# A change to a kernel

A Trainium2 kernel in Tile for eight cores. Each change is traced through the code before it is run; then its result is given, and at the end why.

## The inputs

From the reference program:

~~~python
D_MODEL = 2048
BATCH = 1
SEQ = 256
DEPTH = 1
CONV_CH = D_MODEL // 2
CONV_K = 31
HEAD_DIM = 128
HEADS_PER_GROUP = 4
DILATED_GROUPS = ((128, 1), (512, 4), (2048, 16))
N_GROUPS = len(DILATED_GROUPS)
N_ATTN_HEADS = HEADS_PER_GROUP * N_GROUPS
ATTN_WIDTH = N_ATTN_HEADS * HEAD_DIM
ATTN_OUT_WIDTH = HEADS_PER_GROUP * HEAD_DIM
BAND_BLOCK = 128
OFF_Q = 2 * CONV_CH
OFF_K = OFF_Q + ATTN_WIDTH
OFF_V = OFF_K + ATTN_WIDTH
OFF_G = OFF_V + ATTN_WIDTH
IN_COLS = OFF_G + 2 * D_MODEL
PEER_HEADS = 8
PEER_NKEYS = 128
PEER_EXPERTS = PEER_NKEYS * PEER_NKEYS
PEER_TOPK = 16
PEER_QDIM = 256
PEER_HALF = PEER_QDIM // 2
PEER_CHUNK = 128
EPS = 1e-6
kernel_name = "hybrid_conv_dilatedattn_peer_adaln"
_drawn_inputs = setup_float32
def setup_float32(seed: int = 0) -> dict:
    key = jax.random.key(0)
    ks = jax.random.split(key, 24)
    D, L = D_MODEL, DEPTH
    nrm = lambda k, shape, s: jax.random.normal(k, shape, jnp.float32) * s
    return {
        "x": nrm(ks[0], (BATCH, SEQ, D), 1.0),
        "c": nrm(ks[1], (BATCH, D), 1.0),
        "norm1_g": 1.0 + nrm(ks[2], (L, D), 0.02),
        "norm2_g": 1.0 + nrm(ks[3], (L, D), 0.02),
        "w_ada": nrm(ks[4], (L, D, 6 * D), 0.5 * D ** -0.5),
        "b_ada": nrm(ks[5], (L, 6 * D), 0.01),
        "w_in": nrm(ks[6], (L, D, IN_COLS), D ** -0.5),
        "conv_dw": nrm(ks[7], (L, CONV_K, CONV_CH), CONV_K ** -0.5),
        "conv_db": nrm(ks[8], (L, CONV_CH), 0.01),
        "conv_ln_g": 1.0 + nrm(ks[9], (L, CONV_CH), 0.02),
        "conv_ln_b": nrm(ks[10], (L, CONV_CH), 0.01),
        "w_conv_out": nrm(ks[11], (L, CONV_CH, D), CONV_CH ** -0.5),
        "b_conv_out": nrm(ks[12], (L, D), 0.01),
        "q_norm_g": 1.0 + nrm(ks[13], (L, N_ATTN_HEADS, HEAD_DIM), 0.02),
        "k_norm_g": 1.0 + nrm(ks[14], (L, N_ATTN_HEADS, HEAD_DIM), 0.02),
        "w_attn_o": nrm(ks[15], (L, ATTN_OUT_WIDTH, D), ATTN_OUT_WIDTH ** -0.5),
        "w_out": nrm(ks[16], (L, D, D), D ** -0.5),
        "peer_w_q": nrm(ks[17], (L, D, PEER_HEADS * PEER_QDIM), D ** -0.5),
        "peer_sub_keys": nrm(ks[18], (L, PEER_HEADS, 2, PEER_NKEYS, PEER_HALF), PEER_HALF ** -0.5),
        "peer_w_up": nrm(ks[19], (L, PEER_EXPERTS, D), D ** -0.5),
        "peer_w_down": nrm(ks[20], (L, PEER_EXPERTS, D), PEER_HEADS ** -0.5),
    }
def setup_float32(seed=0):
    import zlib
    import numpy as np
    out = dict(_drawn_inputs(seed))
    spreads = {}
    factors = {'norm1_g': 8.0,
     'norm2_g': 22.509,
     'b_ada': 6.273,
     'conv_db': 35.296,
     'conv_ln_g': 25.219,
     'conv_ln_b': 52.955,
     'b_conv_out': 37.258,
     'q_norm_g': 8.0,
     'k_norm_g': 8.0}
    for name, (base, spread) in spreads.items():
        noise = np.random.default_rng([zlib.crc32(name.encode()), seed]).standard_normal(out[name].shape)
        drawn = base * np.exp(spread * noise) if base else spread * noise
        out[name] = __import__('jax').numpy.asarray(drawn.astype(out[name].dtype))
    for name, factor in factors.items():
        out[name] = (out[name] * factor).astype(out[name].dtype)
    return out
def setup_inputs():
    return {k: jnp.asarray(v).astype(jnp.bfloat16) for k, v in setup_float32(0).items()}
~~~

## The kernel

This version passes the check below. Parts that the changes do not touch are left out, as marked.

~~~python
import contextlib
import concourse.bass as bass
from concourse import mybir
from concourse.masks import make_identity
G8 = [list(range(8))]
E8 = ("core_a", "core_b", "hbm")
F32 = mybir.dt.float32
F16 = mybir.dt.float16
BF = mybir.dt.bfloat16
I32 = mybir.dt.int32
U32 = mybir.dt.uint32
A = mybir.ActivationFunctionType
O = mybir.AluOpType
AX = mybir.AxisListType
EPS = 1e-6
DEPTH = 4
OFF_Q, OFF_K, OFF_V, OFF_G = 2048, 3584, 5120, 6656
def input_shard_spec():
    return {
        "norm2_g": (None, E8),
        "conv_dw": (None, None, E8),
        "conv_db": (None, E8),
# ... lines 23 to 32 left out
    }
def exchange(tc, items):
    with tc.collective(replica_groups=G8, shared_outs=[it[0] for it in items], sems=len(items)) as cc:
        incs = []
        for sem, (o, i, kind, pat) in zip(cc.sems, items):
            incs.append(cc.remote_dma_broadcast_einops(o, i, remote_sem=sem, **{kind: pat}))
        return [cc.wait_inc(sem, inc, acquire=[it[0]]) for sem, inc, it in zip(cc.sems, incs, items)]
def kernel(tc, ins, outs):
    nc = tc.nc
    ET = mybir.EngineType
    with tc.manual_schedule(engines={ET.PE, ET.DVE, ET.Activation}):
        _body(tc, ins, outs)
def _body(tc, ins, outs):
    nc = tc.nc
    V, S, P, T = nc.vector, nc.scalar, nc.gpsimd, nc.tensor
    flight, holds = [], []
    def behind(i, other, why):
        tc.add_manual_dep(i.ins, other.ins.name, mybir.DependencyInfo(mybir.DependencyClass.Sync, mybir.DependencyReason.DATA), reason=why)
    depth = [DEPTH]
    def load(out, in_):
        i = nc.sync.dma_start(out=out, in_=in_)
        if len(flight) >= depth[0]:
            behind(i, flight[-depth[0]], "load depth")
        while holds:
            behind(i, holds.pop(), "exchange first")
        flight.append(i)
    def rsqrt(o, x_, tmp, n):
        V.tensor_single_scalar(tmp[:, 0:n].bitcast(I32), x_.bitcast(I32), 1, op=O.arith_shift_right)
        V.tensor_scalar(o.bitcast(I32), tmp[:, 0:n].bitcast(I32), -1.0, 1597463007.0, op0=O.mult, op1=O.add)
        for _ in range(2):
            V.tensor_tensor(tmp[:, 0:n], o, o, op=O.mult)
            V.scalar_tensor_tensor(tmp[:, 0:n], tmp[:, 0:n], -0.5, x_, op0=O.mult, op1=O.mult)
            V.scalar_tensor_tensor(o, tmp[:, 0:n], 1.5, o, op0=O.add, op1=O.mult)
# ... lines 66 to 70 left out
    with contextlib.ExitStack() as es:
        cst = es.enter_context(tc.sbuf_pool(name="cst", bufs=1))
        big = es.enter_context(tc.sbuf_pool(name="big", bufs=1))
        upp = es.enter_context(tc.sbuf_pool(name="upp", bufs=1))
        act = es.enter_context(tc.sbuf_pool(name="act", bufs=1))
        sm = es.enter_context(tc.sbuf_pool(name="sm", bufs=1))
        ps = es.enter_context(tc.psum_pool(name="ps", bufs=1))
        K = 1024
        def pa(name, bufs=4):
            return ps.tile([128, 512], F32, name=name, tag="a", bufs=bufs)
        def ptr(name, dt=F16):
            return ps.tile([128, 1024], dt, name=name, tag="t", bufs=2)
        def pss(name, shape=(128, 512), dt=F32):
            return ps.tile(list(shape), dt, name=name, tag="s", bufs=2)
        cT = cst.tile([128, 16], BF, name="cT")
        nc.sync.dma_start(out=cT[:], in_=ins["c"][0].rearrange("(p j) -> p j", p=128))
        xv = ins["x"][0].rearrange("(a p) d -> p a d", p=128)
        x = act.tile([128, 2, 2048], BF, name="x", offset=0)
        wada = ins["w_ada"][0].rearrange("(p j) n -> p j n", p=128)
        ada = [upp.tile([128, 16, 256], BF, name=f"ada{c}", offset=c * 8 * K) for c in range(6)]
        def load_ada(c):
            for h in range(4):
                load(ada[c][:, h * 4:h * 4 + 4], wada[:, h * 4:h * 4 + 4, bass.ds(pid * 256 + c * 2048, 256)])
        for a_ in range(2):
# ... lines 95 to 97 left out
        vecA = cst.tile([16, 128], BF, name="vecA")
        sdma(out=vecA[:], in_=ins["norm1_g"][0].rearrange("(j p) -> j p", p=128))
        bad = cst.tile([6, 256], BF, name="bad")
# ... lines 101 to 103 left out
        win = ins["w_in"][0].rearrange("(k p) n -> p k n", p=128)
        def load_w(dst, col, w=256, step=4):
            for h in range(0, 16, step):
                load(dst[:, h:h + step], win[:, h:h + step, bass.ds(col, w)])
        wg = big.tile([128, 2, 16, 128], BF, name="wg", offset=0)
        wqk = big.tile([128, 16, 512], BF, name="wqk", offset=8 * K)
        wv = big.tile([128, 16, 256], BF, name="wv", offset=24 * K)
        wgt = big.tile([128, 2, 16, 256], BF, name="wgt", offset=32 * K)
# ... lines 112 to 114 left out
        vec = cst.tile([42, 128], BF, name="vec")
# ... lines 116 to 123 left out
        skey = sm.tile([128, 2, 128], BF, name="skey")
# ... lines 125 to 130 left out
        wao = big.tile([128, 4, 256], BF, name="wao", offset=60 * K)
        load(wao[:], ins["w_attn_o"][0].rearrange("(r p) n -> p r n", p=128))
        wco = big.tile([128, 8, 256], BF, name="wco", offset=56 * K)
        for h in range(2):
            load(wco[:, h * 4:h * 4 + 4], ins["w_conv_out"][0].rearrange("(r p) n -> p r n", p=128)[:, h * 4:h * 4 + 4])
        xo = sm.tile([128, 2, 256], BF, name="xo")
# ... lines 137 to 140 left out
        wo = big.tile([128, 16, 256], BF, name="wo", offset=48 * K)
        for h in range(4):
            load(wo[:, h * 4:h * 4 + 4], ins["w_out"][0].rearrange("(k p) n -> p k n", p=128)[:, h * 4:h * 4 + 4])
        wq = sm.tile([128, 16, 256], BF, name="wq")
        for h in range(4):
            load(wq[:, h * 4:h * 4 + 4], ins["peer_w_q"][0].rearrange("(p k) n -> p k n", p=128)[:, h * 4:h * 4 + 4])
        id32 = cst.tile([128, 128], F32, name="id32")
        make_identity(nc, id32[:])
        iota = cst.tile([128, 128], F16, name="iota")
        P.iota(iota[:], pattern=[[1, 128]], base=0, channel_multiplier=0, allow_small_or_imprecise_dtypes=True)
        dist = act.tile([128, 512], I32, name="dist", offset=24 * K)
        P.iota(dist[:].rearrange("p (a b) -> p a b", a=2), pattern=[[128, 2], [-1, 256]], base=0, channel_multiplier=1)
        id16 = cst.tile([128, 128], F16, name="id16")
        V.tensor_copy(id16[:], id32[:])
        idb = cst.tile([128, 128], BF, name="idb")
        V.tensor_copy(idb[:], id32[:])
        ones = cst.tile([128, 128], F32, name="ones")
        V.memset(ones[:], 1.0)
        wrm = cst.tile([128, 512], BF, name="wrm")
        V.memset(wrm[:], 0.5)
        def warm(n):
            pw = pa("pw")
            for _ in range(n):
                T.matmul(pw[:], idb[:], wrm[:], start=True, stop=True)
        u = sm.tile([128, 286], F16, name="u")
        V.memset(u[:, 0:30], 0.0)
        th = sm.tile([128, 16], F32, name="th")
        S.activation(th[:], cT[:], A.Tanh, scale=0.5)
        sc_ = sm.tile([128, 16], F32, name="sc_")
        V.scalar_tensor_tensor(sc_[:], th[:], 1.0, cT[:], op0=O.add, op1=O.mult)
        sil = cst.tile([128, 16, 2], F16, name="sil")
        V.tensor_scalar(sil[:, :, 0], sc_[:], 0.5, None, op0=O.mult)
        V.scalar_tensor_tensor(sil[:, :, 1], sc_[:], 0.5, sil[:, :, 0], op0=O.mult, op1=O.subtract)
        xss = sm.tile([128, 2, 2], F32, name="xss")
        xn = act.tile([128, 2, 2048], F16, name="xn", offset=8 * K)
        xsc = act.tile([128, 2, 1024], F32, name="xsc", offset=16 * K)
        for a_ in range(2):
# ... lines 178 to 180 left out
        xr = sm.tile([128, 2], F32, name="xr")
        xs1 = sm.tile([128, 2], F32, name="xs1")
        rtmp = sm.tile([128, 8], F32, name="rtmp")
# ... lines 184 to 186 left out
        for a_ in range(2):
# ... lines 188 to 190 left out
        for ct in range(2):
            T.transpose(vpa[:, 64 + 6 * ct:70 + 6 * ct], bad[:, ct * 128:(ct + 1) * 128], idb[0:6, 0:6])
        vTA = cst.tile([128, 28], F32, name="vTA")
# ... lines 194 to 197 left out
        mod = cst.tile([128, 6, 2], F32, name="mod")
        def gemv(chs, name):
            n = len(chs)
            gp = pss(name)
            for i, c in enumerate(chs):
                for j in range(16):
                    for ct in range(2):
                        T.matmul(gp[:, (i * 2 + ct) * 2:(i * 2 + ct) * 2 + 2], ada[c][:, j, ct * 128:(ct + 1) * 128],
                                 sil[:, j, :], start=(i == 0 and j == 0 and ct == 0), stop=(j == 15), skip_group_check=True)
            gv = gp[:, 0:4 * n].rearrange("p (c t) -> p c t", t=2)
            c0 = chs[0]
            mv = mod[:, c0:c0 + n, :].rearrange("p a b -> p (a b)")
            V.tensor_copy(mv, gv[:, :, 0])
            V.tensor_tensor(mv, mv, gv[:, :, 1], op=O.add)
            V.tensor_tensor(mod[:, c0:c0 + n, :], mod[:, c0:c0 + n, :], bada[:, c0:c0 + n, :], op=O.add)
        gemv([0, 1], "gp1")
        xT = []
        for q in range(4):
            pt = ps.tile([128, 4, 256], F16, name=f"xT{q}", tag="a", bufs=4)
# ... lines 217 to 220 left out
        m1r = sm.tile([128, 8, 4], F32, name="m1r")
        exchange(tc, [(m1r[:], mod[:, 0:2, :].rearrange("p a b -> p (a b)"), "repeat", "R p f -> S p R f")])
        a1 = sm.tile([128, 16], F32, name="a1")
# ... lines 224 to 226 left out
        hT = act.tile([128, 16, 256], F16, name="hT", offset=16 * K)
# ... lines 228 to 234 left out
        vT = cst.tile([128, 42], F32, name="vT")
        qkg = cst.tile([128, 2], F32, name="qkg")
        lnh = cst.tile([128, 2], F32, name="lnh")
        skT = cst.tile([128, 2, 128], BF, name="skT")
        dg = upp.tile([128, 31, 128], BF, name="dg", offset=48 * K)
        def columns():
            vps = ptr("vps", BF)
            T.transpose(vps[:, 0:42], vec[:], idb[0:42, 0:42])
            V.tensor_copy(vT[:], vps[:, 0:42])
            V.scalar_tensor_tensor(qkg[:], vT[:, 38:40], 128.0 ** -0.5, vT[:, 40:42], op0=O.mult, op1=O.mult)
            V.tensor_scalar(lnh[:], vT[:, 32:34], 0.5, None, op0=O.mult)
            for k in range(31):
                P.tensor_scalar(dg[:, k, :], idb[:], vT[:, k:k + 1], 0.5, op0=O.mult, op1=O.mult)
        msk = act.tile([128, 3, 512], F32, name="msk", offset=26 * K)
        dtmp = act.tile([128, 512], I32, name="dtmp", offset=32 * K)
# ... lines 250 to 255 left out
        bias = upp.tile([128, 2, 256], F32, name="bias", offset=62 * K)
        V.tensor_scalar(bias[:].rearrange("p a b -> p (a b)"), msk[:, bass.ds(grp, 1), :].rearrange("p a b -> p (a b)"),
                        1e30, -1e30, op0=O.mult, op1=O.add)
        qss = sm.tile([128, 2, 4], F32, name="qss")
        qn = upp.tile([128, 2, 512], F16, name="qn", offset=56 * K)
        vv = sm.tile([128, 2, 256], F16, name="vv")
        sq_ = sm.tile([128, 2, 128], F32, name="sq_")
        qr = sm.tile([128, 2, 4], F32, name="qr")
        pqk = []
        for a_ in range(2):
            pqk.append(pa(f"pqk{a_}"))
        for a_ in range(2):
# ... lines 268 to 274 left out
        for a_ in range(2):
# ... lines 276 to 278 left out
        for a_ in range(2):
# ... lines 280 to 291 left out
        pg = pa("pg")
        def glu(i):
            for k in range(16):
                T.matmul(pg[:, i * 256:(i + 1) * 256], wg[:, i, k, :], hT[:, k, :], start=(k == 0), stop=(k == 15))
        glu(0)
        glu(1)
        tg = sm.tile([128, 256], F32, name="tg")
        S.activation(tg[:], pg[:, 256:512], A.Tanh, scale=0.5)
        qkT = act.tile([128, 4, 256], F16, name="qkT", offset=32 * K)
        ptq = [ptr("ptq0"), ptr("ptq1")]
        for a_ in range(2):
# ... lines 303 to 308 left out
        md = sm.tile([128, 8], F32, name="md")
        mdv = md[:].rearrange("p (a j t) -> p a j t", a=2, j=2)
        nm = sm.tile([128, 4], F32, name="nm")
        sb_ = act.tile([128, 4, 256], F32, name="sb_", offset=28 * K)
        pr = upp.tile([128, 4, 256], F16, name="pr", offset=58 * K)
        prT = upp.tile([128, 4, 256], F16, name="prT", offset=60 * K)
        def score(ix):
            a_, j = ix // 2, ix % 2
            p_ = pss(f"psc{ix}")
            T.matmul(p_[:, 0:256], qkT[:, j, a_ * 128:(a_ + 1) * 128], qkT[:, 2 + j, :], start=True, stop=True)
            V.tensor_tensor(sb_[:, ix, :], p_[:, 0:256], bias[:, a_, :], op=O.add)
            V.reduce_max(mdv[:, a_, j, 0:1], sb_[:, ix, :], axis=AX.X)
            V.tensor_scalar(nm[:, ix:ix + 1], mdv[:, a_, j, 0:1], -1.0, None, op0=O.mult)
            S.activation(pr[:, ix, :], sb_[:, ix, :], A.Exp, bias=nm[:, ix:ix + 1], accum_out=mdv[:, a_, j, 1:2])
        def probT(ix):
            a_ = ix // 2
            pt = ptr(f"ptp{ix}")
            for kk in range(a_ + 1):
                T.transpose(pt[:, kk * 128:(kk + 1) * 128], pr[:, ix, kk * 128:(kk + 1) * 128], id16[:])
            S.copy(prT[:, ix, 0:(a_ + 1) * 128], pt[:, 0:(a_ + 1) * 128])
        def attnv(ix):
            a_, j = ix // 2, ix % 2
            for kk in range(a_ + 1):
                T.matmul(po[:, ix * 128:(ix + 1) * 128], prT[:, ix, kk * 128:(kk + 1) * 128], vv[:, kk, j * 128:(j + 1) * 128],
                         start=(kk == 0), stop=(kk == a_))
        tgt = act.tile([128, 4, 256], F32, name="tgt", offset=24 * K)
        pgt = [pa("pgt0"), None]
        def gate(i, ct):
            for k in range(16):
                T.matmul(pgt[i][:, ct * 256:(ct + 1) * 256], wgt[:, i, k, ct * 128:(ct + 1) * 128], hT[:, k, :],
                         start=(k == 0), stop=(k == 15))
        pc = pa("pc")
        def conv(k0, k1):
            for k in range(k0, k1):
                T.matmul(pc[:, 0:256], dg[:, k, :], u[:, k:k + 256], start=(k == 0), stop=(k == 30))
# ... lines 344 to 348 left out
        mdr = sm.tile([128, 8, 8], F32, name="mdr")
        exchange(tc, [(mdr[:], md[:], "repeat", "R p f -> S p R f")])
        conv(16, 31)
        cv = big.tile([128, 2, 256], F32, name="cv", offset=0)
# ... lines 353 to 358 left out
        cst_s = big.tile([1, 512], F32, name="cst_s", offset=2 * K)
        V.tensor_copy(cst_s[:], pst[:])
        str_ = big.tile([8, 512], F32, name="str_", offset=4 * K)
# ... lines 362 to 369 left out
        M = sm.tile([128, 2, 4], F32, name="M")
        V.tensor_tensor(M[:], m6[:, 0, :, :, 0], m6[:, 1, :, :, 0], op=O.max)
        V.tensor_tensor(M[:], M[:], m6[:, 2, :, :, 0], op=O.max)
        ex = sm.tile([128, 3, 2, 4], F32, name="ex")
# ... lines 374 to 376 left out
        zs = sm.tile([128, 3, 2, 4], F32, name="zs")
        for g in range(3):
            V.tensor_tensor(zs[:, g], ex[:, g], m6[:, g, :, :, 1], op=O.mult)
        zz = sm.tile([128, 2, 4], F32, name="zz")
# ... lines 381 to 383 left out
        fo = sm.tile([128, 4], F32, name="fo")
        V.tensor_tensor(fo[:], ex[:].rearrange("p g b c -> p (g b) c")[:, bass.ds(unit, 1), :].rearrange("p a c -> p (a c)"),
                        zz[:, bass.ds(par, 1), :].rearrange("p a c -> p (a c)"), op=O.mult)
        of = sm.tile([128, 4, 128], F16, name="of")
# ... lines 388 to 390 left out
        for a_ in range(2):
# ... lines 392 to 394 left out
        st = sm.tile([128, 2, 2], F32, name="st")
        V.tensor_scalar(st[:].rearrange("p a b -> p (a b)"), pls[:, 0:4], 1.0 / 1024, None, op0=O.mult)
        m2 = sm.tile([128, 2], F32, name="m2")
# ... lines 398 to 400 left out
        lnr = sm.tile([128, 4], F32, name="lnr")
# ... lines 402 to 407 left out
        oT = sm.tile([128, 512], F16, name="oT")
        S.copy(oT[:], pot[:, 0:512])
        orr = act.tile([128, 8, 512], F16, name="orr", offset=8 * K)
# ... lines 411 to 415 left out
        ln1 = big.tile([128, 256], F32, name="ln1", offset=6 * K)
# ... lines 417 to 419 left out
        ln2 = big.tile([128, 256], F32, name="ln2", offset=7 * K)
        S.activation(ln2[:], ln1[:], A.Tanh)
        uf = sm.tile([128, 256], F16, name="uf")
        V.scalar_tensor_tensor(uf[:], ln2[:], 1.0, ln1[:], op0=O.add, op1=O.mult)
        ur = act.tile([128, 8, 256], F16, name="ur", offset=0)
# ... lines 425 to 430 left out
        mg = sm.tile([128, 2, 256], F16, name="mg")
        yc = act.tile([128, 512], F32, name="yc", offset=4 * K)
        ya = act.tile([128, 512], F32, name="ya", offset=6 * K)
        pya = pa("pya")
        for ct in range(2):
            for r in range(6):
                for j in range(2):
                    T.matmul(pya[:, ct * 256:(ct + 1) * 256], wao[:, (r % 2) * 2 + j, ct * 128:(ct + 1) * 128],
                             orr[:, r, j * 256:(j + 1) * 256], start=(r == 0 and j == 0), stop=(r == 5 and j == 1))
        for ct in range(2):
            V.tensor_scalar(yc[:, ct * 256:(ct + 1) * 256], tgt[:, ct, :], 1.0, vT[:, 36 + ct:37 + ct], op0=O.add, op1=O.mult)
        V.scalar_tensor_tensor(ya[:], tgt[:, 2:4, :].rearrange("p a b -> p (a b)"), 1.0, pya[:], op0=O.add, op1=O.mult)
        V.tensor_tensor(ya[:], ya[:], yc[:], op=O.add)
        pyc = pa("pyc")
        for ct in range(2):
# ... lines 446 to 450 left out
        mr = act.tile([128, 2, 8, 256], F16, name="mr", offset=16 * K)
        arrived = exchange(tc, [(mr[:, ct], mg[:, ct, :], "repeat", "R p f -> S p R f") for ct in range(2)])
        raw = []
        def load_up(q):
            off = (8, 16, 24, 32, 40, 0, 56, 48)[q] * K
            if q in PEQ:
                t = big.tile([128, 2, 2048], BF, name=f"upr{q}", offset=off)
                raw.append(t)
                for i in range(2):
                    for h in range(2):
                        e = q * 2 + i
                        load(t[:, i, h * 1024:(h + 1) * 1024], ins["peer_w_up"][0, e * 128:(e + 1) * 128, h * 1024:(h + 1) * 1024])
                return
            t = big.tile([128, 8, 512], BF, name=f"upr{q}", offset=off)
            raw.append(t)
            for b in range(4):
                load(t[b * 32:(b + 1) * 32], ins["peer_w_up"][0, q * 256:(q + 1) * 256, b * 512:(b + 1) * 512].rearrange("(g e) f -> e g f", g=8))
        upT = []
        PEQ = (3,)
        def up_turn():
            e = len(upT)
            if e // 2 in PEQ:
                t = upp.tile([128, 16, 128], BF, name=f"upT{e}", offset=e * 4 * K)
                for h in range(2):
                    pt = ptr(f"ptu{e}_{h}", BF)
                    for k in range(8):
                        T.transpose(pt[:, k * 128:(k + 1) * 128], raw[e // 2][:, e % 2, h * 8 + k:2048:16], idb[:])
                    S.copy(t[:, h * 8:h * 8 + 8, :].rearrange("p a b -> p (a b)"), pt[:])
                upT.append([t[:, k, :] for k in range(16)])
                return
            t = upp.tile([128, 8, 4, 32], I32, name=f"upT{e}", offset=e * 4 * K)
            src = raw[e // 2][:, (e % 2) * 4:(e % 2) * 4 + 4, :].rearrange("p g f -> p (g f)").bitcast(I32)
            V.transpose(t[:].rearrange("p c g e -> p g c e"), src.rearrange("p (g i c) -> p g c i", g=4, i=32))
            v = t[:].rearrange("p c g e -> p (c g e)").bitcast(BF).rearrange("p (c n s) -> p c s n", c=8, s=2)
            upT.append([v[:, k // 2, k % 2, :] for k in range(16)])
# ... lines 486 to 490 left out
        modr = sm.tile([128, 2, 256], F32, name="modr")
        v2 = sm.tile([128, 2, 2], F32, name="v2")
        V.scalar_tensor_tensor(v2[:, 1], mod[:, 4, :], 1.0, vT[:, 34:36], op0=O.add, op1=O.mult)
        V.tensor_scalar(v2[:, 0], mod[:, 2, :], 0.5, None, op0=O.mult)
        vh = sm.tile([128, 2, 2, 2], F16, name="vh")
# ... lines 496 to 508 left out
        for ct in range(2):
            T.matmul(psh[0:1, ct * 128:(ct + 1) * 128], mod[:, 3, ct:ct + 1], id32[:], start=True, stop=True)
        shr = sm.tile([1, 256], F32, name="shr")
        S.copy(shr[:], psh[0:1, 0:256])
        ptm = pa("ptm")
        x1 = sm.tile([128, 2, 256], F32, name="x1")
        xq = act.tile([128, 2, 256], F32, name="xq", offset=10 * K)
        xa = sm.tile([128, 2, 256], F16, name="xa")
        ss = sm.tile([128, 2], F32, name="ss")
        x1q = act.tile([128, 2, 256], F32, name="x1q", offset=6 * K)
        ga2 = act.tile([128, 256], F32, name="ga2", offset=12 * K)
        xoa = act.tile([128, 2, 256], F32, name="xoa", offset=13 * K)
        V.tensor_tensor(ga2[:], modr[:, 0, :], modr[:, 1, :], op=O.mult)
        V.tensor_tensor(xoa[:], xo[:], modr[:, 1, :].unsqueeze(1).to_broadcast([128, 2, 256]), op=O.mult)
        for a_ in range(2):
# ... lines 524 to 533 left out
        sh16 = sm.tile([16, 16], F16, name="sh16")
        S.copy(sh16[:], psh[0:16, 256:272])
        xaT = act.tile([16, 16, 256], F16, name="xaT", offset=8 * K)
        pxt = [ps.tile([128, 4, 256], F16, name=f"pxt{q}", tag="ta"[q // 2], bufs=(2, 4)[q // 2]) for q in range(4)]
        for a_ in range(2):
            for k in range(16):
                T.transpose(pxt[k // 4][0:16, k % 4, a_ * 128:(a_ + 1) * 128], xa[:, a_, k:256:16], id16[:])
        for q in range(4):
            if q % 2 == 0:
                V.tensor_copy(xaT[:, q * 4:q * 4 + 4, :], pxt[q][0:16])
            else:
                S.copy(xaT[:, q * 4:q * 4 + 4, :], pxt[q][0:16])
        ssr = sm.tile([128, 8, 2], F32, name="ssr")
        sh2r = sm.tile([128, 16], F16, name="sh2r")
        xr2 = act.tile([128, 16, 256], F16, name="xr2", offset=0)
        arrived = exchange(tc, [(ssr[:], ss[:], "repeat", "R p f -> S p R f"),
                      (sh2r[:], sh16[:], "repeat", "R p f -> S (R p) f")]
                 + [(xr2[:, h * 8:h * 8 + 8].rearrange("p k t -> p (k t)"), xaT[:, h * 8:h * 8 + 8].rearrange("p k t -> p (k t)"),
                     "repeat", "R p f -> S (R p) f") for h in range(2)])
        warm(12)
        st2 = sm.tile([128, 2], F32, name="st2")
        V.reduce_sum(st2[:], ssr[:].rearrange("p r a -> p a r"), axis=AX.X)
        r2 = sm.tile([128, 2], F32, name="r2")
        V.tensor_scalar(st2[:], st2[:], 1.0 / 2048, EPS, op0=O.mult, op1=O.add)
        rsqrt(r2[:], st2[:], rtmp, 2)
        up_turn()
        up_turn()
        pnb = pss("pnb")
        for a_ in range(2):
            T.matmul(pnb[:, a_ * 128:(a_ + 1) * 128], r2[:, a_:a_ + 1].to_broadcast([128, 128]), id32[:], start=True, stop=True)
        warm(6)
        rs = sm.tile([128, 256], F16, name="rs")
        V.tensor_copy(rs[:], pnb[:, 0:256])
        h2 = act.tile([128, 16, 258], F16, name="h2", offset=24 * K)
        V.tensor_copy(h2[:, :, 256], sh2r[:])
        for q in range(4):
            V.tensor_tensor(h2[:, q * 4:q * 4 + 4, 0:256], xr2[:, q * 4:q * 4 + 4, :], rs[:].unsqueeze(1).to_broadcast([128, 4, 256]), op=O.mult)
        holds.append(arrived[-1])
        for q in range(4, 8):
            load_up(q)
            if q == 4:
                load_ada(5)
        for _ in range(2):
            up_turn()
        qT = sm.tile([128, 2, 256], F16, name="qT")
        qb = sm.tile([128, 2], F32, name="qb")
# ... lines 580 to 585 left out
        sc = act.tile([128, 4, 128], F32, name="sc", offset=12 * K)
        psc = pa("pscore")
        for a_ in range(2):
# ... lines 589 to 592 left out
        ga = act.tile([128, 16, 256], F16, name="ga", offset=16 * K)
        ub = sm.tile([128, 16], F32, name="ub")
        def up(e):
            p_ = pa(f"pu{e}")
            for k in range(16):
                T.matmul(p_[:, 0:257], upT[e][k], h2[:, k, 0:257], start=(k == 0), stop=(k == 15))
            S.copy(ub[:, e:e + 1], p_[:, 256:257])
            S.activation(ga[:, e, :], p_[:, 0:256], A.Gelu, bias=ub[:, e:e + 1])
        sct = sm.tile([128, 2, 128], F32, name="sct")
        tv = sm.tile([128, 4, 16], F32, name="tv")
        ti = sm.tile([128, 4, 16], U32, name="ti")
# ... lines 604 to 620 left out
        tf = sm.tile([128, 4, 16], F16, name="tf")
        V.tensor_copy(tf[:], ti[:])
        lst = act.tile([16, 3, 256], F16, name="lst", offset=14 * K)
        cand = act.tile([128, 2, 16, 16], F32, name="cand", offset=8 * K)
        cdt = act.tile([128, 2, 256], F32, name="cdt", offset=10 * K)
        top = sm.tile([128, 2, 16], F32, name="top")
        ci = sm.tile([128, 2, 16], U32, name="ci")
        for a_ in range(2):
# ... lines 629 to 631 left out
        for a_ in range(2):
            V.max(top[:, a_, 0:8], cf[a_])
        for a_ in range(2):
            V.match_replace(out=cdt[:, a_], in_to_replace=top[:, a_, 0:8], in_values=cf[a_], imm_value=-3e38)
        for a_ in range(2):
            V.max(top[:, a_, 8:16], cdt[:, a_])
        ee = sm.tile([128, 2, 16], F32, name="ee")
        e2 = sm.tile([128, 2, 16], F32, name="e2")
        es_ = sm.tile([128, 2], F32, name="es_")
        V.tensor_tensor(ee[:], top[:], top[:, :, 0:1].to_broadcast([128, 2, 16]), op=O.subtract)
        S.activation(ee[:], ee[:], A.Tanh, scale=0.5)
        for a_ in range(2):
# ... lines 644 to 647 left out
        cij = sm.tile([128, 2, 2, 16], U32, name="cij")
        V.tensor_single_scalar(cij[:, 0], ci[:], 4, op=O.logical_shift_right)
        V.tensor_single_scalar(cij[:, 1], ci[:], 15, op=O.bitwise_and)
        cfl = sm.tile([128, 2, 32], F16, name="cfl")
        V.tensor_copy(cfl[:], cij[:].rearrange("p i a k -> p i (a k)"))
        oh = sm.tile([128, 2, 32, 16], F16, name="oh")
        ef = sm.tile([128, 2, 32], F32, name="ef")
# ... lines 655 to 663 left out
        pk = sm.tile([128, 3, 2, 16], F16, name="pk")
# ... lines 665 to 669 left out
        V.reciprocal(es_[:], es_[:])
        V.tensor_tensor(pk[:, 2], ee[:], es_[:].unsqueeze(2).to_broadcast([128, 2, 16]), op=O.mult)
        up(6)
        pl = ptr("pl")
# ... lines 674 to 677 left out
        lr = sm.tile([128, 3, 32], F16, name="lr")
        exchange(tc, [(lr[:], lst[:], "rearrange", "R k c (S t) -> S (R k) c t")])
        up_turn()
        up(7)
        up(8)
        gemv([5], "gp5")
        idg = sm.tile([128, 2, 128], F16, name="idg")
        for ct in range(2):
            S.activation(idg[:, ct, :], id32[:], A.Identity, scale=mod[:, 5, ct:ct + 1])
        lrf = sm.tile([128, 3, 32], F32, name="lrf")
        V.tensor_copy(lrf[:], lr[:])
        oh1 = upp.tile([128, 32, 128], F16, name="oh1", offset=0)
        oh2 = upp.tile([128, 32, 128], F16, name="oh2", offset=8 * K)
        gs = upp.tile([128, 8, 16, 32], F16, name="gs", offset=16 * K)
        gr = upp.tile([128, 8, 16, 32], F16, name="gr", offset=24 * K)
        osq = sm.tile([128, 2, 4, 128], F16, name="osq")
        def onehots(q):
            for t in range(q * 4, q * 4 + 4):
                V.tensor_scalar(oh1[:, t, :], iota[:], lrf[:, 0, t:t + 1], lrf[:, 2, t:t + 1], op0=O.is_equal, op1=O.mult)
                if q in (0, 1, 2, 7):
                    S.activation(osq[:, q % 2, t % 4, :], iota[:], A.Square, scale=-1.0, bias=lrf[:, 1, t:t + 1])
                else:
                    (P if q in (3, 4, 5, 6) else V).tensor_scalar(oh2[:, t, :], iota[:], lrf[:, 1, t:t + 1], None, op0=O.is_equal)
            if q in (0, 1, 2, 7):
                S.activation(oh2[:, q * 4:q * 4 + 4, :].rearrange("p a b -> p (a b)"), osq[:, q % 2].rearrange("p a b -> p (a b)"),
                             A.Relu, scale=-1.0, bias=ones[:, 0:1])
        qorder = (0, 3, 1, 4, 2, 5, 7, 6)
        def outer(n):
            q = qorder[n]
            p_ = pss(f"pG{q}")
            for i in range(4):
                T.matmul(p_[:, i * 128:(i + 1) * 128], oh2[:, q * 4 + i, :], oh1[:, q * 4 + i, :], start=True, stop=True)
            dst = gs[:, :, :, q * 4:q * 4 + 4].rearrange("p s n t -> p t (s n)")
            if n % 2:
                V.tensor_copy(dst, p_[:].rearrange("p (t n) -> p t n", t=4))
            else:
                S.copy(dst, p_[:].rearrange("p (t n) -> p t n", t=4))
        for q, e in zip(qorder, (None, 9, None, 10, None, 11, None, None)):
            onehots(q)
            if e is not None:
                up_turn()
                up(e)
        up_turn()
        outer(0)
        outer(1)
        up(12)
        up_turn()
        for n in (2, 3, 4):
            outer(n)
        up(13)
        up_turn()
        for n in (5, 6, 7):
            outer(n)
        up_turn()
        exchange(tc, [(gr[:].rearrange("p s n t -> p s (n t)"), gs[:].rearrange("p s n t -> p s (n t)"), "rearrange", "R P S F -> S P R F")])
        up(14)
        up(15)
        wd = []
        for q in range(8):
            t = big.tile([128, 2, 2048], BF, name=f"wd{q}", offset=(8, 16, 24, 32, 40, 0, 56, 48)[q] * K)
# ... lines 738 to 742 left out
        for a_ in range(2):
# ... lines 744 to 746 left out
        ov = out[0].rearrange("(a p) (r f) -> p a r f", p=128, r=8)
        sp, rp, fr = [], [], []
        for a_ in range(2):
            sp.append(upp.tile([128, 2, 8, 128], F16, name=f"sp{a_}", offset=(32 + a_ * 4) * K))
            rp.append(upp.tile([128, 2, 8, 128], F16, name=f"rp{a_}", offset=(40 + a_ * 4) * K))
            fr.append(upp.tile([128, 8, 256], BF, name=f"fr{a_}", offset=(48 + a_ * 4) * K))
        def put(a_, s, p_):
            dst = sp[a_][:, s // 2, s % 2 * 4:s % 2 * 4 + 4].rearrange("p r t -> p (r t)")
            if s % 2:
                V.tensor_copy(dst, p_[:])
            else:
                S.copy(dst, p_[:])
        def scatter(a_, cts):
            exchange(tc, [(rp[a_][:, ct], sp[a_][:, ct], "rearrange", "R P S F -> S P R F") for ct in cts])
        def dcol(s, i):
            return ((s % 2 * 4 + i) * 2 + s // 2) * 128
        def finish(a_):
            pf = pss(f"pf{a_}")
            for ct in range(2):
                for r in range(8):
                    T.matmul(pf[:, ct * 128:(ct + 1) * 128], rp[a_][:, ct, r, :], idg[:, ct, :], start=(r == 0), stop=(r == 7))
            fs = sm.tile([128, 256], BF, name=f"fs{a_}")
            V.tensor_tensor(fs[:], pf[:, 0:256], x1[:, a_, :], op=O.add)
            exchange(tc, [(fr[a_][:], fs[:], "repeat", "R p f -> S p R f")])
            nc.sync.dma_start(out=ov[:, a_], in_=fr[a_][:])
        pd = [pa(f"pd0_{s}") for s in range(4)]
        for e in range(16):
            for s in range(4):
                for i in range(4):
                    d = dcol(s, i)
                    T.matmul(pd[s][:, i * 128:(i + 1) * 128], wd[e][:, d:d + 128], ga[:, e, 0:128],
                             start=(e == 0 and i == 0), stop=(e == 15), skip_group_check=True)
        for s in range(4):
            put(0, s, pd[s])
        scatter(0, (0, 1))
        for s in range(4):
            p_ = pa(f"pd1_{s}")
            for i in range(4):
                d = dcol(s, i)
                for e in range(16):
                    T.matmul(p_[:, i * 128:(i + 1) * 128], wd[e][:, d:d + 128], ga[:, e, 128:256],
                             start=(e == 0), stop=(e == 15))
            put(1, s, p_)
            if s == 1:
                finish(0)
            if s % 2:
                scatter(1, (s // 2,))
        finish(1)
~~~

## The check

Each version is built for the chip and then run in the instruction-level simulator with its race detector on. The run must end, and the outputs must be finite and agree with the reference within bounds. A version can fail by a data race, a semaphore race, a deadlock, NaN or inf, wrong values, a read of memory that it has not written, or a refusal by the build. The simulator fills memory that was never written with NaN and refuses most reads of bytes that still belong to an earlier tile. Tile gives a tile its slot at its first write; tiles of one tag take their slots in the order in which the code first writes them, while other ready work may be reordered; a deadlock over slots is found when the kernel is built. The race detector takes semaphore waits and drains, with what follows from them, as order. Queue order serves between TensorE's matmuls and transposes, except in the row-tile case below; on another engine it does not order a compute instruction's write after an earlier compute instruction's read, whatever the distance. It also counts as data races, when nothing orders them, two engines on one PSUM bank and 32-partition quadrant, reads included; two matmuls from different row tiles of one tiling mode into one bank and quadrant; and two Pool instructions in which different Q7 cores both read or both write the same 16 partitions, the cores being counted from each operand's start partition. A wait on an engine's compute instruction covers its earlier compute instructions. Most reads of SBUF or PSUM bytes last written under another tensor's name are refused, padding included.

## Change 1, to the kernel above

~~~diff
--- before.py
+++ after.py
@@ -40,7 +40,7 @@
 def kernel(tc, ins, outs):
     nc = tc.nc
     ET = mybir.EngineType
-    with tc.manual_schedule(engines={ET.PE, ET.DVE, ET.Activation}):
+    with tc.manual_schedule(engines={ET.PE, ET.DVE, ET.Activation, ET.SP}):
         _body(tc, ins, outs)
 def _body(tc, ins, outs):
     nc = tc.nc
@@ -431,12 +431,15 @@
         mg = sm.tile([128, 2, 256], F16, name="mg")
         yc = act.tile([128, 512], F32, name="yc", offset=4 * K)
         ya = act.tile([128, 512], F32, name="ya", offset=6 * K)
+        osum = sm.tile([128, 2, 512], F16, name="osum")
+        o3 = orr[:, 0:6, :].rearrange("p (g b) f -> p g b f", b=2)
+        V.tensor_tensor(osum[:], o3[:, 0], o3[:, 1], op=O.add)
+        V.tensor_tensor(osum[:], osum[:], o3[:, 2], op=O.add)
         pya = pa("pya")
         for ct in range(2):
-            for r in range(6):
-                for j in range(2):
-                    T.matmul(pya[:, ct * 256:(ct + 1) * 256], wao[:, (r % 2) * 2 + j, ct * 128:(ct + 1) * 128],
-                             orr[:, r, j * 256:(j + 1) * 256], start=(r == 0 and j == 0), stop=(r == 5 and j == 1))
+            for h in range(4):
+                T.matmul(pya[:, ct * 256:(ct + 1) * 256], wao[:, h, ct * 128:(ct + 1) * 128],
+                         osum[:, h // 2, h % 2 * 256:(h % 2 + 1) * 256], start=(h == 0), stop=(h == 3))
         for ct in range(2):
             V.tensor_scalar(yc[:, ct * 256:(ct + 1) * 256], tgt[:, ct, :], 1.0, vT[:, 36 + ct:37 + ct], op0=O.add, op1=O.mult)
         V.scalar_tensor_tensor(ya[:], tgt[:, 2:4, :].rearrange("p a b -> p (a b)"), 1.0, pya[:], op0=O.add, op1=O.mult)
@@ -533,48 +536,48 @@
             T.matmul(psh[0:16, 256 + k:257 + k], shr[:, k:256:16], ones[0:1, 0:1], start=True, stop=True)
         sh16 = sm.tile([16, 16], F16, name="sh16")
         S.copy(sh16[:], psh[0:16, 256:272])
-        xaT = act.tile([16, 16, 256], F16, name="xaT", offset=8 * K)
-        pxt = [ps.tile([128, 4, 256], F16, name=f"pxt{q}", tag="ta"[q // 2], bufs=(2, 4)[q // 2]) for q in range(4)]
-        for a_ in range(2):
+        xaT = act.tile([16, 2, 16, 128], F16, name="xaT", offset=8 * K)
+        for a_ in range(2):
+            pxt = [ps.tile([128, 8, 128], F16, name=f"pxt{a_}{h}", tag="ta"[a_], bufs=(2, 4)[a_]) for h in range(2)]
             for k in range(16):
-                T.transpose(pxt[k // 4][0:16, k % 4, a_ * 128:(a_ + 1) * 128], xa[:, a_, k:256:16], id16[:])
-        for q in range(4):
-            if q % 2 == 0:
-                V.tensor_copy(xaT[:, q * 4:q * 4 + 4, :], pxt[q][0:16])
-            else:
-                S.copy(xaT[:, q * 4:q * 4 + 4, :], pxt[q][0:16])
+                T.transpose(pxt[k // 8][0:16, k % 8, :], xa[:, a_, k:256:16], id16[:])
+            V.tensor_copy(xaT[:, a_, 0:8, :], pxt[0][0:16])
+            S.copy(xaT[:, a_, 8:16, :], pxt[1][0:16])
         ssr = sm.tile([128, 8, 2], F32, name="ssr")
         sh2r = sm.tile([128, 16], F16, name="sh2r")
-        xr2 = act.tile([128, 16, 256], F16, name="xr2", offset=0)
-        arrived = exchange(tc, [(ssr[:], ss[:], "repeat", "R p f -> S p R f"),
-                      (sh2r[:], sh16[:], "repeat", "R p f -> S (R p) f")]
-                 + [(xr2[:, h * 8:h * 8 + 8].rearrange("p k t -> p (k t)"), xaT[:, h * 8:h * 8 + 8].rearrange("p k t -> p (k t)"),
-                     "repeat", "R p f -> S (R p) f") for h in range(2)])
-        warm(12)
+        xr2 = act.tile([128, 2, 16, 128], F16, name="xr2", offset=0)
+        arrived = exchange(tc, [(ssr[:], ss[:], "repeat", "R p f -> S p R f")]
+                           + [(xr2[:, a_].rearrange("p k t -> p (k t)"), xaT[:, a_].rearrange("p k t -> p (k t)"),
+                               "repeat", "R p f -> S (R p) f") for a_ in range(2)]
+                           + [(sh2r[:], sh16[:], "repeat", "R p f -> S (R p) f")])
+        warm(10)
         st2 = sm.tile([128, 2], F32, name="st2")
         V.reduce_sum(st2[:], ssr[:].rearrange("p r a -> p a r"), axis=AX.X)
         r2 = sm.tile([128, 2], F32, name="r2")
         V.tensor_scalar(st2[:], st2[:], 1.0 / 2048, EPS, op0=O.mult, op1=O.add)
         rsqrt(r2[:], st2[:], rtmp, 2)
-        up_turn()
-        up_turn()
         pnb = pss("pnb")
         for a_ in range(2):
             T.matmul(pnb[:, a_ * 128:(a_ + 1) * 128], r2[:, a_:a_ + 1].to_broadcast([128, 128]), id32[:], start=True, stop=True)
-        warm(6)
+        warm(4)
         rs = sm.tile([128, 256], F16, name="rs")
         V.tensor_copy(rs[:], pnb[:, 0:256])
         h2 = act.tile([128, 16, 258], F16, name="h2", offset=24 * K)
+        V.tensor_tensor(h2[:, :, 0:128], xr2[:, 0], rs[:, 0:128].unsqueeze(1).to_broadcast([128, 16, 128]), op=O.mult)
         V.tensor_copy(h2[:, :, 256], sh2r[:])
-        for q in range(4):
-            V.tensor_tensor(h2[:, q * 4:q * 4 + 4, 0:256], xr2[:, q * 4:q * 4 + 4, :], rs[:].unsqueeze(1).to_broadcast([128, 4, 256]), op=O.mult)
+        for q in range(2):
+            V.tensor_tensor(h2[:, q * 8:q * 8 + 8, 128:256], xr2[:, 1, q * 8:q * 8 + 8, :], rs[:, 128:256].unsqueeze(1).to_broadcast([128, 8, 128]), op=O.mult)
         holds.append(arrived[-1])
         for q in range(4, 8):
             load_up(q)
             if q == 4:
                 load_ada(5)
-        for _ in range(2):
+        for _ in range(4):
             up_turn()
+        x1h = sm.tile([128, 2, 256], F16, name="x1h")
+        x1l = sm.tile([128, 2, 256], F16, name="x1l")
+        S.copy(x1h[:], x1[:])
+        P.tensor_tensor(x1l[:], x1[:], x1h[:], op=O.subtract)
         qT = sm.tile([128, 2, 256], F16, name="qT")
         qb = sm.tile([128, 2], F32, name="qb")
         for i in range(2):
@@ -669,7 +672,6 @@
         V.reduce_sum(es_[:], ee[:], axis=AX.X)
         V.reciprocal(es_[:], es_[:])
         V.tensor_tensor(pk[:, 2], ee[:], es_[:].unsqueeze(2).to_broadcast([128, 2, 16]), op=O.mult)
-        up(6)
         pl = ptr("pl")
         for i in range(3):
             for a_ in range(2):
@@ -677,13 +679,11 @@
         V.tensor_copy(lst[:].rearrange("k c t -> k (c t)"), pl[0:16, 0:768])
         lr = sm.tile([128, 3, 32], F16, name="lr")
         exchange(tc, [(lr[:], lst[:], "rearrange", "R k c (S t) -> S (R k) c t")])
+        up(6)
+        up_turn()
         up_turn()
         up(7)
         up(8)
-        gemv([5], "gp5")
-        idg = sm.tile([128, 2, 128], F16, name="idg")
-        for ct in range(2):
-            S.activation(idg[:, ct, :], id32[:], A.Identity, scale=mod[:, 5, ct:ct + 1])
         lrf = sm.tile([128, 3, 32], F32, name="lrf")
         V.tensor_copy(lrf[:], lr[:])
         oh1 = upp.tile([128, 32, 128], F16, name="oh1", offset=0)
@@ -712,24 +712,25 @@
                 V.tensor_copy(dst, p_[:].rearrange("p (t n) -> p t n", t=4))
             else:
                 S.copy(dst, p_[:].rearrange("p (t n) -> p t n", t=4))
-        for q, e in zip(qorder, (None, 9, None, 10, None, 11, None, None)):
+        for q, e in zip(qorder, (None, None, None, 9, None, 10, None, 11)):
             onehots(q)
             if e is not None:
                 up_turn()
                 up(e)
-        up_turn()
-        outer(0)
-        outer(1)
-        up(12)
-        up_turn()
-        for n in (2, 3, 4):
-            outer(n)
-        up(13)
-        up_turn()
-        for n in (5, 6, 7):
+        for n in range(4):
             outer(n)
         up_turn()
+        up(12)
+        for n in range(4, 8):
+            outer(n)
+        while len(upT) < 16:
+            up_turn()
         exchange(tc, [(gr[:].rearrange("p s n t -> p s (n t)"), gs[:].rearrange("p s n t -> p s (n t)"), "rearrange", "R P S F -> S P R F")])
+        up(13)
+        gemv([5], "gp5")
+        idg = sm.tile([128, 2, 128], F16, name="idg")
+        for ct in range(2):
+            S.activation(idg[:, ct, :], id32[:], A.Identity, scale=mod[:, 5, ct:ct + 1])
         up(14)
         up(15)
         wd = []
@@ -744,51 +745,62 @@
             for h in range(2):
                 v = ga[:, h * 8:h * 8 + 8, a_ * 128:(a_ + 1) * 128].rearrange("p e (r t) -> p e r t", r=4)
                 V.tensor_tensor(v, v, gr[:, a_ * 4:a_ * 4 + 4, h * 8:h * 8 + 8, :].rearrange("p r e t -> p e r t"), op=O.mult)
-        ov = out[0].rearrange("(a p) (r f) -> p a r f", p=128, r=8)
+        chunks = [(0, 128), (128, 64), (192, 64)]
         sp, rp, fr = [], [], []
-        for a_ in range(2):
-            sp.append(upp.tile([128, 2, 8, 128], F16, name=f"sp{a_}", offset=(32 + a_ * 4) * K))
-            rp.append(upp.tile([128, 2, 8, 128], F16, name=f"rp{a_}", offset=(40 + a_ * 4) * K))
-            fr.append(upp.tile([128, 8, 256], BF, name=f"fr{a_}", offset=(48 + a_ * 4) * K))
-        def put(a_, s, p_):
-            dst = sp[a_][:, s // 2, s % 2 * 4:s % 2 * 4 + 4].rearrange("p r t -> p (r t)")
-            if s % 2:
-                V.tensor_copy(dst, p_[:])
-            else:
-                S.copy(dst, p_[:])
-        def scatter(a_, cts):
-            exchange(tc, [(rp[a_][:, ct], sp[a_][:, ct], "rearrange", "R P S F -> S P R F") for ct in cts])
-        def dcol(s, i):
-            return ((s % 2 * 4 + i) * 2 + s // 2) * 128
-        def finish(a_):
-            pf = pss(f"pf{a_}")
+        for c, (t0, n) in enumerate(chunks):
+            o_ = (0, 4, 6)[c]
+            sp.append(upp.tile([128, 2, 8, n], F16, name=f"sp{c}", offset=(32 + o_) * K))
+            rp.append(upp.tile([128, 2, 8, n], F16, name=f"rp{c}", offset=(40 + o_) * K))
+            fr.append(upp.tile([n, 8, 256], BF, name=f"fr{c}", offset=(48 + 4 * c) * K))
+        def scatter(c, cts):
+            exchange(tc, [(rp[c][:, ct], sp[c][:, ct], "rearrange", "R P S F -> S P R F") for ct in cts])
+        pf = {}
+        def begin(c):
+            t0, n = chunks[c]
+            pf[c] = pss(f"pf{c}")
+            for l, v in enumerate((x1h, x1l)):
+                T.matmul(pf[c][0:n, 0:256], id16[:, t0 % 128:t0 % 128 + n], v[:, t0 // 128, :], start=(l == 0), stop=False, skip_group_check=True)
+        def finish(c):
+            t0, n = chunks[c]
             for ct in range(2):
                 for r in range(8):
-                    T.matmul(pf[:, ct * 128:(ct + 1) * 128], rp[a_][:, ct, r, :], idg[:, ct, :], start=(r == 0), stop=(r == 7))
-            fs = sm.tile([128, 256], BF, name=f"fs{a_}")
-            V.tensor_tensor(fs[:], pf[:, 0:256], x1[:, a_, :], op=O.add)
-            exchange(tc, [(fr[a_][:], fs[:], "repeat", "R p f -> S p R f")])
-            nc.sync.dma_start(out=ov[:, a_], in_=fr[a_][:])
+                    T.matmul(pf[c][0:n, ct * 128:(ct + 1) * 128], rp[c][:, ct, r, :], idg[:, ct, :], start=False, stop=(r == 7), skip_group_check=True)
+            fs = sm.tile([n, 256], BF, name=f"fs{c}")
+            V.tensor_copy(fs[:], pf[c][0:n, 0:256])
+            exchange(tc, [(fr[c][:], fs[:], "repeat", "R p f -> S p R f")])
+            nc.sync.dma_start(out=out[0][t0:t0 + n, :].rearrange("p (r f) -> p r f", r=8), in_=fr[c][:])
+        def evac(k, o_, i_):
+            if k % 2:
+                V.tensor_copy(o_, i_)
+            else:
+                S.copy(o_, i_)
         pd = [pa(f"pd0_{s}") for s in range(4)]
         for e in range(16):
             for s in range(4):
                 for i in range(4):
-                    d = dcol(s, i)
+                    d = ((s % 2 * 4 + i) * 2 + s // 2) * 128
                     T.matmul(pd[s][:, i * 128:(i + 1) * 128], wd[e][:, d:d + 128], ga[:, e, 0:128],
                              start=(e == 0 and i == 0), stop=(e == 15), skip_group_check=True)
         for s in range(4):
-            put(0, s, pd[s])
+            evac(s, sp[0][:, s // 2, s % 2 * 4:s % 2 * 4 + 4].rearrange("p r t -> p (r t)"), pd[s][:])
+        begin(0)
         scatter(0, (0, 1))
-        for s in range(4):
-            p_ = pa(f"pd1_{s}")
-            for i in range(4):
-                d = dcol(s, i)
-                for e in range(16):
-                    T.matmul(p_[:, i * 128:(i + 1) * 128], wd[e][:, d:d + 128], ga[:, e, 128:256],
-                             start=(e == 0), stop=(e == 15))
-            put(1, s, p_)
-            if s == 1:
-                finish(0)
-            if s % 2:
-                scatter(1, (s // 2,))
-        finish(1)
+        for c in (1, 2):
+            t0, n = chunks[c]
+            for ct in range(2):
+                p_ = pa(f"pd{c}_{ct}")
+                for r in range(8):
+                    for e in range(16):
+                        T.matmul(p_[:, r * n:(r + 1) * n], wd[e][:, r * 256 + ct * 128:r * 256 + (ct + 1) * 128], ga[:, e, t0:t0 + n],
+                                 start=(e == 0), stop=(e == 15))
+                    if c == 2 and r == 0 and ct == 1:
+                        finish(1)
+                evac(ct, sp[c][:, ct].rearrange("p r t -> p (r t)"), p_[:])
+                if (c, ct) == (1, 0):
+                    finish(0)
+                    begin(1)
+                if c == 2 and ct == 0:
+                    begin(2)
+                    scatter(2, (0,))
+            scatter(c, (1,) if c == 2 else (0, 1))
+        finish(2)
~~~

### Trace

1. Hunks in order.
 - `manual_schedule` gains `ET.SP`, so loads issue in code order.
 - `osum` (sm) sums `orr` over three groups; `pya` takes 4 matmuls per `ct` instead of 12.
 - `xaT`, `pxt`, `xr2` are laid out by token half. The exchange puts `sh2r` last, `warm` counts shrink, two `up_turn` calls move later, `h2` is written in three pieces, and `x1h`/`x1l` appear.
 - `up(6)` goes after the `lr` exchange, with one more `up_turn`. `gemv([5])` and `idg` are removed there.
 - The one-hot loop gets new `up` positions; `while len(upT) < 16` is added; `gemv([5])` and `idg` return after `up(13)`.
 - The tail uses three token chunks, with `pf` opened by `begin` on tag "s", and new `sp`, `rp`, `fr` shapes.

2. SP in code order. Could a load wait on something that only a later SP instruction allows? `behind` names earlier loads, and `holds.pop()` names `arrived[-1]`, which is created before it. Overwrites in `big`, such as `wd` over `upr`, wait for `up_turn` reads that stand earlier in the code. The printed waits all point backwards on SP; the engine that issues the exchanges is not shown.

3. `osum`. `orr[:, 0:6]` viewed as `(g b)` with b=2 gives r = 2g+b. The old weight index was `(r % 2) * 2 + j` = 2b+j. The new one is h, with `osum[:, h // 2, h % 2 * 256...]`: h=0 is b=0, j=0; h=2 is b=1, j=0; h=3 is b=1, j=1. The same products come out, with F16 rounding of three terms. `osum` is written on VectorE before PE reads it, and Tile supplies the waits. Closed.

4. `pxt`. Each `[128, 8, 128]` F16 is 2048 bytes, one bank. a_=0 takes both "t" slots and a_=1 takes two "a" slots, where `ptm` is also a tile. Each transpose writes 128 F16 elements, a run of even length on a 4-byte boundary, so the pairing of 2-byte transposes that the Trainium skill's PSUM page describes leaves every element at its own address. k=0, 7, 8, 15 go to pxt[0] 0, pxt[0] 7, pxt[1] 0, pxt[1] 7. The copies write `xaT[:, a_, 0:8]` and `8:16`, which is the same k.

5. `xr2` has 2·16·128·2 = 8192 bytes, as before. `(R p)` is 8·16 = 128 partitions. `h2[:, :, 0:128]` gets half 0, `128:256` gets half 1 in q=0 and q=1 (k 0..7, 8..15), and column 256 gets `sh2r`. `up` reads `0:257`, all written. `arrived[-1]` now names the wait for `sh2r`; that is merely another earlier wait for `holds`.

6. `x1h`/`x1l`. ScalarE writes `x1h`; Pool reads `x1` and `x1h` and writes `x1l`, all in SBUF, which Pool may touch. F16 high plus low restores `x1` closely enough for a BF output. Nothing fails here.

7. Moving `gemv([5])`. Which bytes does it read, and who else uses them? `ada[c]` has `offset=c * 8 * K` and 16·256·2 = 8 KiB, so `ada[5]` occupies upp 40K to 48K. It is filled by `load_ada(5)` inside `if q == 4:`, after the `h2` writes. `upT{e}` has `offset=e * 4 * K` and 4 KiB: `upT10` is 40K to 44K and `upT11` is 44K to 48K. Both lie wholly inside `ada[5]`.

8. Order before the change. After `gemv([5])` the old text has 3 turns in the one-hot loop and 4 more outside it. With 16 in total, 9 stand before it: upT0 to upT8. So upT10 was built after `gemv([5])` had read `ada[5]`, and the release came first.

9. Order after the change. Some turns lie in omitted lines, but the count is recoverable: 9 old turns minus the 5 printed ones leaves 4. Now there are 4 plus 4, then two after `up(6)`, which makes 10: upT0 to upT9. The loop pairs `qorder` with `(None, None, None, 9, None, 10, None, 11)`. The first turn, at the fourth trip, builds upT10, then `up(9)`. The second builds upT11, then `up(10)`; the third builds upT12, then `up(11)`. Then upT13, `up(12)`, upT14 and upT15 follow, then the `gr` exchange, `up(13)`, and only then `gemv([5])`. Even without the count, `up(10)` and `up(11)` index `upT[10]` and `upT[11]` and stand before `gemv([5])`.

10. What happens at upT10's first write? Its index is 10, 10 // 2 = 5 is not in `PEQ = (3,)`, so it is `V.transpose(t[:]...)` into 40K to 44K. A tile gets its space at its first write, and the space is held by `ada[5]`, whose release depends on all its accessors. The last of those are the 32 matmuls of `gemv([5])`: `ada[c][:, j, ct * 128:(ct + 1) * 128]`, j 0 to 15.

11. Can those matmuls go first? PE is in `manual_schedule`, so its order is the code's. In front of `gemv([5])` stand `up(10)` to `up(13)`, and `up(10)` reads `upT10`. So upT10's write waits for the release of `ada[5]`, which waits for `gemv([5])`, which waits behind `up(10)` on PE, which waits for upT10. DVE is in code order too, so the transpose stays in front. The cycle is closed, with no data value involved.

12. Could `ada[5]` instead be loaded after upT10, leaving no cycle? `load_ada(5)` stands before even the four turns, and SP is now in code order. No other line gives `ada[5]` another offset. If the builder instead let the overlap go through, `gemv([5])` would read bytes that upT10 and upT11 had written, which is a refused read; the release rule comes before that.

13. The remaining tail. `chunks` (0,128), (128,64), (192,64): `id16[:, t0 % 128:...]` gives columns 0:128, 0:64, 64:128 with v halves 0, 1, 1, which is right. `begin` uses `start=(l == 0)` once in its bank and quadrants, and `finish` adds with `start=False`. Tag "s" has 2 slots; pf2 takes pf0's, whose read in `finish(0)` is earlier. `p_` uses 8·64 = 512 columns, one bank. `finish(1)` follows `scatter(1, (0, 1))`, and `finish(2)` follows both halves of chunk 2. `sp`, `rp`, `fr` occupy 32K to 60K without overlap among themselves.

14. Weighing. The tail, the exchange and `osum` close on their lines. The overlap of `ada[5]` with upT10/upT11 is certain on any schedule that keeps PE and DVE in code order. It should show at the build as a deadlock over space, before any simulation; a refusal as a stale read is the lesser possibility.

Verdict before the run: it deadlocks (chance of passing: 4 in 100).

### Result

The version deadlocked.

~~~text
concourse.bass_interp.DeadlockException: Deadlock detected!
Tile upT10_1652 (needed by I-1653, InstStreamTranspose from kernel.py::486) is waiting for a slot of tag 'offset=40960 bytes=4096 bufs=1 align_bytes=32' of pool 'upp' (bufs=1); live tiles on the bytes of that tag's free slots: ada5_145.
Tile wd5_1947 (needed by I-1948, InstDMACopy from kernel.py::53) is waiting for a slot of tag 'offset=0 bytes=8192 bufs=1 align_bytes=32' of pool 'big' (bufs=1); all of that tag's slots are held by upr5_1235.
If the tiles on a line above must be live at the same time, raise bufs= for their tag or give some of them another tag.
If tiles on the same bytes must be live at the same time, give one of them other bytes, for example with offset= or a larger ring window.
Core 0, ins I-1673, InstTensorScalarPtr from kernel.py::696 deadlocked waiting for instruction I-1653, InstStreamTranspose from kernel.py::486 to start in instruction I-1673
Core 0, ins I-1675, InstTensorScalarPtr from kernel.py::696 deadlocked waiting for instruction I-1673, InstTensorScalarPtr from kernel.py::696 to start in instruction I-1675
Core 0, ins I-1677, InstTensorScalarPtr from kernel.py::696 deadlocked waiting for instruction I-1675, InstTensorScalarPtr from kernel.py::696 to start in instruction I-1677
Core 0, ins I-1691, InstStreamTranspose from kernel.py::486 deadlocked waiting for instruction I-1688, InstTensorScalarPtr from kernel.py::696 to start in instruction I-1691
Core 0, ins I-1693, InstMatmult fr
~~~

## Trying a fix

Steps 7 to 11 found this fault. `upT10_1652`, needed by I-1653 at `offset=40960 bytes=4096`, waits for `ada5_145`; that is upp 40K. `wd5_1947` waiting for `upr5_1235` follows, since upT10 reads `raw[5]`. The message is cut. The repair puts `gemv([5])` before that turn.

~~~diff
--- before.py
+++ after.py
@@ -685,4 +685,8 @@
         up(7)
         up(8)
+        gemv([5], "gp5")
+        idg = sm.tile([128, 2, 128], F16, name="idg")
+        for ct in range(2):
+            S.activation(idg[:, ct, :], id32[:], A.Identity, scale=mod[:, 5, ct:ct + 1])
         lrf = sm.tile([128, 3, 32], F32, name="lrf")
         V.tensor_copy(lrf[:], lr[:])
@@ -728,8 +732,4 @@
         exchange(tc, [(gr[:].rearrange("p s n t -> p s (n t)"), gs[:].rearrange("p s n t -> p s (n t)"), "rearrange", "R P S F -> S P R F")])
         up(13)
-        gemv([5], "gp5")
-        idg = sm.tile([128, 2, 128], F16, name="idg")
-        for ct in range(2):
-            S.activation(idg[:, ct, :], id32[:], A.Identity, scale=mod[:, 5, ct:ct + 1])
         up(14)
         up(15)
~~~

Ten turns stand before the moved call, so upT0 to upT9 end at 40K and `ada[5]` is read and released before upT10 and upT11 are written. The load of `ada[5]` stands earlier on SP. The tile takes a slot of tag "s" where the unchanged kernel took one. What remains is a second fault that the deadlock hid, in the SP order or the new tail; the trace's counts there hold, so a pass is likely. Chance of passing: 82 in 100.

The patched version passed the check.

The pass confirms the cycle over `ada[5]`, and that no second fault stood behind it in the simulator; the patched version was not run on a chip. The patch cures the fault for the check. It gives up the change's later place for `gemv([5])` and `idg`. Other bytes for `ada[5]` would also break the cycle, if there is room for them. The forecast's "Ten turns" counts four turns in left-out lines. They follow from the total of 16: `up(15)` reads `upT[15]`, a seventeenth turn would index `raw[8]`, and no line is left out between the old `gemv([5])` and `up(15)`.

## Why change 1 failed

A tile with a fixed offset claims its bytes at its first write, by the check's text, and by Tile's release rule keeps them until all its accessors are done. An engine in `manual_schedule` cannot run a later reader early to free them. Before the change, `gemv([5])` stood ahead of `up(9)` and its turn, so `ada[5]` had been read before any turn wrote over its bytes.

On a chip. The build stops while the instructions are being ordered, so no program exists and nothing reaches a chip.

The trace in hindsight. Steps 7 to 11 decided the case and hold. The message settles step 14's doubt between a deadlock and a stale read.

Step 9's total rests partly on four turns in left-out lines, inferred as 9 − 5; the `upT[10]` argument did not need it. Step 2 found that the printed waits on SP point backwards, and the stuck wd5 load fits a consequence. The patched version keeps `ET.SP` in the manual schedule, the tail, the exchange and `osum`, and passed with them together; no run tested one of them alone.

To carry over. When a consumer moves later past writes into fixed offsets, list every tile first written after its operand on bytes that overlap it, and check that the consumer does not wait, through data or the order of an in-order engine, for the first write of any of them.
